# A change to a kernel

A Trainium2 kernel in raw Bass. Each change is traced through the code before it is run; then its result is given, and at the end why.

## The inputs

From the reference program:

~~~python
D_MODEL = 2048
BATCH = 1
SEQ = 256
DEPTH = 1
PLE_DIM = 256
EPS = 1e-6
N_HEADS_MLA = 16
Q_LORA = 512
KV_LORA = 512
QK_NOPE = 128
QK_ROPE = 64
V_DIM = 128
QK_DIM = QK_NOPE + QK_ROPE
ROPE_THETA = 10000.0
Q_BLOCK = 128
SSM_EXPAND = 2
D_INNER = SSM_EXPAND * D_MODEL
SSM_HEADDIM = 64
N_HEADS_SSM = D_INNER // SSM_HEADDIM
SSM_GROUPS = 8
HEADS_PER_GROUP = N_HEADS_SSM // SSM_GROUPS
D_STATE = 128
CONV_WIDTH = 4
CHUNK = 256
CONV_DIM = D_INNER + 2 * SSM_GROUPS * D_STATE
D_FF = ((8 * D_MODEL // 3 + 255) // 256) * 256
IN_SPLITS = (Q_LORA, KV_LORA, QK_ROPE, D_INNER, CONV_DIM, N_HEADS_SSM, D_MODEL, D_MODEL)
D_IN_PROJ = Q_LORA + KV_LORA + QK_ROPE + D_INNER + CONV_DIM + N_HEADS_SSM + 2 * D_MODEL
kernel_name = "hybrid_mla_ssd_gated_block"
~~~

The reference program's inputs, by name, type and shape:

~~~text
x: float32 [1, 256, 2048]
p: float32 [1, 1, 256, 256]
positions: int32 [1, 256]
mix_norm_pre: float32 [1, 2048]
mix_norm_post: float32 [1, 2048]
w_in: float32 [1, 2048, 15488]
q_norm: float32 [1, 512]
w_uq: float32 [1, 512, 3072]
kv_norm: float32 [1, 512]
w_ukv: float32 [1, 512, 4096]
conv_w: float32 [1, 4, 6144]
conv_b: float32 [1, 6144]
dt_bias: float32 [1, 64]
a_log: float32 [1, 64]
d_skip: float32 [1, 64]
ssm_norm: float32 [1, 4096]
w_attn_o: float32 [1, 2048, 2048]
w_ssm_o: float32 [1, 4096, 2048]
w_out: float32 [1, 2048, 2048]
ffn_norm_pre: float32 [1, 2048]
ffn_norm_post: float32 [1, 2048]
w_gate: float32 [1, 2048, 5632]
w_up: float32 [1, 2048, 5632]
w_down: float32 [1, 5632, 2048]
ple_norm_pre: float32 [1, 2048]
ple_norm_post: float32 [1, 2048]
w_ple_gate: float32 [1, 2048, 2048]
w_ple: float32 [1, 256, 2048]
~~~

## The kernel

This version passes the check below. Parts that the changes do not touch are left out, as marked.

~~~python
from contextlib import ExitStack
import numpy as np
import concourse.bass as bass
from concourse import mybir
F32 = mybir.dt.float32
F32R = mybir.dt.float32r
I32 = mybir.dt.int32
ALU = mybir.AluOpType
ACT = mybir.ActivationFunctionType
D_MODEL, SEQ, PLE_DIM, EPS = 2048, 256, 256, 1e-6
HEADS, Q_LORA, KV_LORA, NOPE, ROPE, VDIM = 16, 512, 512, 128, 64, 128
QK = NOPE + ROPE
SCALE = float(QK) ** -0.5
THETA = 10000.0
D_INNER, GROUPS, STATE, PDIM = 4096, 8, 128, 64
HEADS_SSM = D_INNER // PDIM
# ... lines 17 to 23 left out
C_X = C_Z + D_INNER
C_B = C_X + D_INNER
C_DT = C_X + CONV_DIM
C_GA = C_DT + HEADS_SSM
C_GS = C_GA + D_MODEL
P = 128
KT = D_MODEL // P
NEG = -1.0e30
# ... lines 32 to 38 stand in the diff
    "at": (4, 8),
    "ao": (8, 8),
    "wo": (8, 4),
    "ff": (8, 22),
    "dn": (24, 4),
    "pl": (4, 1),
    "pg": (8, 4),
# ... lines 46 to 60 left out
def build(nc, x, p_in, positions, mix_norm_pre, mix_norm_post, w_in, q_norm, w_uq, kv_norm, w_ukv,
# ... lines 62 to 64 left out
    V, S, T = nc.vector, nc.scalar, nc.tensor
# ... lines 66 to 74 left out
    END = H0 + 16384
    assert END <= 229344
    def region(start, end):
        at = [start]
# ... lines 79 to 86 left out
    cst = const("cst", [P, 384])
    ident, tri, ones, tri_ones = cst[:, 0:128], cst[:, 128:256], cst[:, 256:384], cst[:, 128:384]
# ... lines 89 to 97 left out
    kr, r_q, r_kv = keep[:, 0, :], keep[:, 1, :], keep[:, 2, :]
# ... lines 99 to 101 left out
    def at(name, shape, offset, dt=F32):
        return nc.alloc_sbuf_tensor_at(name, list(shape), dt, offset=offset)
    raw = at("raw", [P, RING, CHUNK], RAW0)
    whi = at("whi", [P, RING, CHUNK], HI0, F32R)
    wlo = at("wlo", [P, RING, CHUNK], LO0, F32R)
    u = at("u", [P, KT, 2, SEQ], U0, F32R)
    g = at("g", [P, 44, 2, SEQ], G0, F32R)
    m = at("m", [P, KT, SEQ], T0)
# ... lines 110 to 120 stand in the diff
    dsk = prep("dsk", [P, HEADS_SSM])
    d_xb, d_e, d_r, d_s, d_s2, d_q, da = (prep(n, [P, 2, HEADS_SSM])
                                          for n in ("d_xb", "d_e", "d_r", "d_s", "d_s2", "d_q", "da"))
    cumt = prep("cumt", [HEADS_SSM, SEQ])
    ssm = region(T0, END)
    acc_q = ssm("acc_q", [P, 2, SEQ])
    rs = ssm("rs", [P, 3, SEQ])
# ... lines 128 to 172 left out
    psum = nc.alloc_psum_tensor("acc", [P, 8, 512], F32)
    def bank(b):
        return psum[:, b, :]
# ... lines 176 to 180 left out
    def sem(name):
        if name not in names:
            names[name] = nc.alloc_semaphore(name)
        return names[name]
    raw_in = [sem(f"raw_in{i}") for i in range(RING)]
    w_in4 = w_in.rearrange("(q t p) n -> q p t n", t=4, p=P)
# ... lines 187 to 192 left out
    w_u4 = w_up.rearrange("(q t p) n -> q p t n", t=4, p=P)
    w_dn = w_down.rearrange("(t p) n -> p t n", p=P)
    w_pg4 = w_ple_gate.rearrange("(q t p) n -> q p t n", t=4, p=P)
# ... lines 196 to 206 stand in the diff
            if q == 0:
                return [w_in4[k][:, :, ds(it * STATE + first, STATE)] for first in (C_B, C_B + GROUPS * STATE)]
            first_col = {1: C_X, 2: C_X + 256, 3: C_Z, 4: C_Z + 256}[q]
            return [w_in4[k][:, :, ds(it * 512 + first_col, 256)]]
        if phase == "cq":
            q, k = divmod(c, 4)
            return [w_in4[k][:, :, 256 * q:256 * q + 256]]
        if phase == "so":
            if c < 4:
                return [w_in4[c][:, :, ds(it * 256 + C_GS, 256)]]
            return [w_so4[c - 4][:, :, ds(it * 256, 256)]]
        if phase == "at":
            if c < 2:
                return [w_uq2[c][:, :, ds(it * (2 * QK) + first, n)]
                        for first, n in ((0, NOPE), (QK, NOPE), (NOPE, ROPE), (QK + NOPE, ROPE))]
            return [w_ukv4[:, :, ds(it * 512 + 256 * hd + NOPE * (c - 2), NOPE)] for hd in range(2)]
        if phase == "ao":
            if c < 4:
                return [w_in4[c][:, :, ds(it * 256 + C_GA, 256)]]
            return [w_ao4[c - 4][:, :, ds(it * 256, 256)]]
        if phase == "wo":
            q, k = divmod(c, 4)
            return [w_wo4[k][:, :, ds(it * 512 + 256 * q, 256)]]
        if phase == "ff":
            return [(w_g4 if c < 4 else w_u4)[c % 4][:, :, ds(it * 256, 256)]]
        if phase == "dn":
            q, k = divmod(c, 12)
            return [w_dn[:, DN_AT[k]:DN_AT[k] + DN_KT[k], ds(it * 512 + 256 * q, 256)]]
        if phase == "pl":
# ... lines 236 to 244 stand in the diff
        if phase == "dn":
            return DN_KT[c % 12] * 256
# ... lines 247 to 253 stand in the diff
        n = n + GROUPS
        if phase == "cq" or phase == "so":
            return n
        more = 3 if c % RING < 2 else 1
        return n + more * (it + 1) if phase == "at" else n + more * PHASES["at"][1]
    ctx = ExitStack()
    block = ctx.enter_context(nc.Block())
    @block.sync
# ... lines 262 to 271 stand in the diff
        sp.dma_start(rows[0:48, 1, :], conv_b.rearrange("(t p) -> t p", p=P)).then_inc(sem("rows_in"), 16)
        sp.dma_start(rows[48:80, 1, :], ssm_norm.rearrange("(t p) -> t p", p=P)).then_inc(sem("rows_in"), 16)
        for i in range(2):
            sp.dma_start(rows[0:96, 2 + i, :],
                         conv_w[2 * i:2 * i + 2, :].rearrange("a (t p) -> (a t) p", p=P)) \
                .then_inc(sem("rows_in"), 16)
# ... lines 278 to 297 stand in the diff
                with sp.Fori(first, its) as it:
                    for c_ in range(per):
                        load(it, c_)
        out_view = out.rearrange("(b p) d -> p b d", p=P)
        for q in range(4):
            sp.wait_ge(sem("ot_ready"), 2 * q + 2)
            sp.dma_start(out_view[:, :, 512 * q:512 * q + 512],
                         ot[:, :, 512 * q:512 * q + 512]).then_inc(sem("out_done"), 16)
        sp.wait_ge(sem("out_done"), 64)
    @block.gpsimd
    def _(pool):
# ... lines 309 to 321 left out
        pool.wait_ge(sem("ssm_lo"), GROUPS + CREDIT["ssm_lo"])
        pool.dma_start(pos_i[:, :], positions.partition_broadcast(P)).then_inc(sem("pos_in"), 16)
        pool.dma_start(rope_c[:, :], rope_in).then_inc(sem("rope_in"), 16)
        pool.wait_ge(sem("chunk_done"), BASE["wo"])
# ... lines 326 to 328 left out
        pool.wait_ge(sem("chunk_done"), BASE["dn"])
        pool.dma_start(p_tok[:, :, :], p_in.rearrange("(b p) d -> p b d", p=P)).then_inc(sem("p_in"), 16)
    @block.tensor
    def _(pe):
        for name, n in CREDIT.items():
            pe.sem_inc(sem(name), n)
        def mm3(o, wh, wl, xh, xl, start, stop):
            T.matmul(o, wh, xh, start=start, stop=False, skip_group_check=True)
            T.matmul(o, wh, xl, start=False, stop=False, skip_group_check=True)
            return T.matmul(o, wl, xh, start=False, stop=stop, skip_group_check=True)
        def begin(phase, it, c):
            pe.wait_ge(sem("lo_ready"), num(phase, it, c) + 1)
        def ring(c, n):
            slot = c % RING
            return (whi[:, slot, :].rearrange("p (t n) -> p t n", n=n),
                    wlo[:, slot, :].rearrange("p (t n) -> p t n", n=n))
        def chunk(phase, it, c, banks, src, kts, start, stop, cols=256):
            begin(phase, it, c)
            wh, wl = ring(c, cols)
            for i, b in enumerate(banks):
                for j, kt in enumerate(kts):
                    if phase in ("ff", "dn"):
                        T.matmul(bank(b), wh[:, j, i * P:i * P + P], src[:, kt, :, :].rearrange("p a s -> p (a s)"),
                                 start=start and j == 0, stop=False, skip_group_check=True)
                        last = T.matmul(bank(b)[:, 0:SEQ], wl[:, j, i * P:i * P + P], src[:, kt, 0, :],
                                        start=False, stop=stop and j == len(kts) - 1, skip_group_check=True)
                        continue
                    last = mm3(bank(b)[:, 0:SEQ], wh[:, j, i * P:i * P + P], wl[:, j, i * P:i * P + P],
                               src[:, kt, 0, :], src[:, kt, 1, :],
                               start and j == 0, stop and j == len(kts) - 1)
            last.then_inc(sem("chunk_done"), 1)
        def group(phase, it, c0, banks, src, k0=0, n=4, after=None):
            for i in range(n):
# ... lines 362 to 367 stand in the diff
        for i, n in enumerate((V_KEEP, 80, 96, 96)):
# ... lines 369 to 388 stand in the diff
                last = mm3(bank(0)[:, 0:SEQ], wh[:, j, :], wl[:, j, :], u[:, kt, 0, :], u[:, kt, 1, :],
                           kt == 0, kt == KT - 1)
            last.then_inc(sem("chunk_done"), 1)
# ... lines 392 to 398 stand in the diff
            T.matmul(bank(6)[:, 0:64], tri, da[:, 0, :], start=True, stop=True)
            T.matmul(bank(6)[:, 64:128], ones, da[:, 0, :], start=True, stop=False)
            T.matmul(bank(6)[:, 64:128], tri, da[:, 1, :], start=False, stop=True).then_inc(sem("cum_mm"), 1)
            T.matmul(bank(7)[0:64, 0:SEQ], da[:, 0, :], tri_ones, start=True, stop=False)
            T.matmul(bank(7)[0:64, P:SEQ], da[:, 1, :], tri, start=False, stop=True).then_inc(sem("cum_mm"), 1)
        def ssd_step(it, c_):
# ... lines 405 to 409 left out
            if c_ in (0, 3):
                blk = c_ // 3
                if blk:
                    pe.wait_ge(sem("cbm_ev"), it)
                for t in range(4):
                    last = T.transpose(bank(7 - blk)[:, t * P:t * P + P], xs[:, t, blk * P:blk * P + P], ident)
                last.then_inc(sem("xtr_mm"), 1)
            if c_ in (5, 7, 9, 11):
# ... lines 418 to 425 left out
                T.matmul(bank(b)[:, 0:256], xdt[:, 0, p, 0:128], ea[:, 0:256], start=True, stop=False,
                         skip_group_check=True)
                T.matmul(bank(b)[:, 128:256], xdt[:, 1, p, 0:128], ea[:, 256:384], start=False, stop=False,
                         skip_group_check=True)
                T.matmul(bank(b)[:, 128:256], xdt[:, 1, p, 64:192], eb[:, 256:384], start=False, stop=False,
                         skip_group_check=True)
                T.matmul(bank(b)[:, 0:256], xdt[:, 0, p, 64:192], eb[:, 0:256], start=False, stop=True,
                             skip_group_check=True).then_inc(sem("y_mm"), 1)
            if c_ == 14:
                pe.wait_ge(sem("sq_ready"), it)
                for t in range(4):
                    last = T.matmul(bank(7)[:, 0:256], ones, sq[:, t, :], start=t == 0, stop=t == 3)
                last.then_inc(sem("ss_mm"), 1)
        def ssm_group(it):
            head = isinstance(it, int)
            for c_ in range(20):
                q, k = divmod(c_, 4)
                banks = ((4, 5), (0, 1), (2, 3), (0, 1), (2, 3))[q]
                if k == 0:
                    if q == 0 and not head:
# ... lines 446 to 462 stand in the diff
        ssm_group(0)
        with pe.Fori(1, GROUPS) as it:
            ssm_group(it)
        for c_ in range(16):
            q, k = divmod(c_, 4)
            banks = ((4, 5), (0, 1), (2, 3), (4, 5))[q]
            if k == 0 and q == 0:
                pe.wait_ge(sem("conv_done"), GROUPS * 6 - 4)
            if k == 0 and q in (1, 2):
                pe.wait_ge(sem("z_act"), GROUPS)
# ... lines 473 to 476 left out
        def so_iter(it, after=None):
# ... lines 478 to 480 left out
            if isinstance(it, int):
                pe.wait_ge(sem("ssm_lo"), GROUPS + CREDIT["ssm_lo"])
            group("so", it, 4, (2, 3), g, n=8)
        def norms_qkv(i):
            if i == 3:
                pe.wait_ge(sem("accq"), ACCQ[4])
                for k in range(2):
                    pe.wait_ge(sem("ms"), GROUPS)
# ... lines 489 to 495 left out
        T.matmul(bank(4)[:, SEQ:2 * SEQ], dupk, kr[0:64, :], start=True, stop=True).then_inc(sem("krot_mm"), 1)
        pe.wait_ge(sem("rkv_ready"), 1)
        for blk in range(2):
            last = T.transpose(bank(5)[:, blk * P:blk * P + P], r_kv[:, blk * P:blk * P + P], ident)
        last.then_inc(sem("rkvt_mm"), 1)
        with pe.Fori(1, 8) as it:
            so_iter(it)
        def attn_rot(it):
# ... lines 504 to 508 left out
            T.matmul(bank(6)[:, 0:SEQ], rotm, qp[:, :], start=True, stop=True).then_inc(sem("rot_mm"), 1)
        def attn_scores(it):
# ... lines 511 to 516 left out
            for hd in range(2):
                for q, o, n in ((0, 0, 128), (1, 128, 256)):
                    t = slice(q * P, q * P + P)
                    T.matmul(bank(4 + hd)[:, o:o + n], qn[:, hd, t], kn[:, hd, 0:n], start=True, stop=False)
                    last = T.matmul(bank(4 + hd)[:, o:o + n], qr[:, hd, t], kpe[:, 0:n], start=False, stop=True)
                last.then_inc(sem("scores_mm"), 1)
        def attn_turn(it):
            for hd in range(2):
# ... lines 525 to 530 left out
                for j in range(3):
                    last = T.transpose(bank(6 + hd)[:, j * P:j * P + P], sc[:, hd, j * P:j * P + P], ident)
                last.then_inc(sem("pt_mm"), 1)
        def attn_values(it):
# ... lines 535 to 541 left out
            last.then_inc(sem("av_mm"), 1)
# ... lines 543 to 594 left out
        for c_ in range(4):
# ... lines 596 to 599 left out
        def ao_iter(it, after=None):
# ... lines 601 to 624 left out
        def two_groups(phase, it, src, k0, free, after=None, gate=None):
# ... lines 626 to 634 left out
        def in_turns(phase, step):
            for c_ in range(8):
                k, q = divmod(c_, 2)
                if q == 0:
                    for j in (2 * k, 2 * k + 1):
# ... lines 640 to 644 left out
                        last.then_inc(sem("hss_mm"), 1)
                    pe.wait_ge(sem("u_lo"), KT * (step + 1) + 4 * k + 4)
# ... lines 647 to 649 left out
        def x_again(c_):
            if c_ in (0, 1, 4, 5):
# ... lines 652 to 655 left out
                for b in (4 + 2 * (i % 2), 5 + 2 * (i % 2)):
# ... lines 657 to 659 left out
                    for k in range(2):
                        for blk in range(2):
                            last = T.transpose(bank(b)[:, k * SEQ + blk * P:k * SEQ + blk * P + P],
                                               x_tok2[:, blk, (kt + k) * P:(kt + k) * P + P], ident)
                    last.then_inc(sem("ht_mm"), 1)
        with pe.Fori(0, 3) as it:
            two_groups("wo", it, g, 16, "wo_cp", gate=mixed_ready)
        two_groups("wo", 3, g, 16, "wo_cp", after=x_again)
        def ss_total(phase, acc, sq_t, b):
# ... lines 669 to 672 left out
            for k in range(2):
                last = T.matmul(bank(b)[:, 0:SEQ], ones, sq_t[:, k, :], start=False, stop=k == 1,
                                skip_group_check=True)
            last.then_inc(sem("tot_mm"), 1)
# ... lines 677 to 689 left out
        def dn_iter(it):
            for c_ in range(24):
# ... lines 692 to 696 left out
                if isinstance(it, int) and c_ == 12:
                    pe.wait_ge(sem("p_in"), 16)
                    for i in range(2):
                        for blk in range(2):
                            last = T.transpose(bank(4)[:, i * SEQ + blk * P:i * SEQ + blk * P + P],
                                               p_tok[:, blk, i * P:i * P + P], ident)
                    last.then_inc(sem("pt8_mm"), 1)
# ... lines 704 to 712 left out
        for c_ in range(4):
# ... lines 714 to 723 left out
        two_groups("pg", 1, u, 0, "pg_ev")
        with pe.Fori(2, 4) as it:
            two_groups("pg", it, u, 0, "pg_ev")
        ss_total("pg", acc_n, sq_n[:, 0, :, :], 4)
        for j in range(8):
# ... lines 729 to 731 left out
            for blk in range(2):
                for k in range(2):
                    last = T.transpose(bank(j)[:, blk * SEQ + k * P:blk * SEQ + k * P + P],
                                       h[:, 2 * j + k, blk * P:blk * P + P], ident)
# ... lines 736 to 745 stand in the diff
            act.wait_ge(sem("chunk_done"), num(phase, it, c_last) + 1)
        def rstd(src, tmp, name, n):
            act.wait_ge(sem(name + "_ms"), n)
# ... lines 749 to 761 stand in the diff
            for k in range(2):
# ... lines 763 to 772 stand in the diff
                                 scale=gp_main[:, 18 + t:19 + t], bias=gp_main[:, 24 + t:25 + t]) \
                                     .then_inc(sem("conv_acc"), 1)
# ... lines 775 to 781 stand in the diff
                conv_first(it, (4, 5), (4, 5))
            if c_ in (10, 14):
                i = (c_ - 10) // 4
                group_end("ssm", it, 7 + 4 * i)
                if not head:
                    act.wait_ge(sem("y_skip"), it * 4 + (2 * i - 2))
                conv_first(it, (2 * i, 2 * i + 1), (2 * i, 2 * i + 1))
            if c_ == 19:
                act.wait_ge(sem("conv_done"), it * 6 + 6)
                S.activation(xs[:, :, :], xs[:, :, :], ACT.Silu).then_inc(sem("xs_act"), 1)
        def ssm_side(it, c_):
            if c_ == 2:
                group_end("ssm", it - 1, 19)
# ... lines 795 to 801 left out
            if c_ == 14:
                act.wait_ge(sem("yz"), it * 4)
                S.activation(sq[:, :, :], z[:, :, :], ACT.Square).then_inc(sem("sq_ready"), 1)
            if c_ == 18:
# ... lines 806 to 808 left out
                S.activation(rs[:, 1, :], rs[:, 1, :], ACT.Exp, scale=-0.5).then_inc(sem("r0"), 1)
                act.wait_ge(sem("yn"), it * 4)
# ... lines 811 to 824 stand in the diff
        with act.Fori(1, GROUPS) as it:
            for c_ in range(20):
                split("ssm", it, c_)
                ssm_side(it, c_)
                ssm_main(it, c_)
        def split_c(q):
# ... lines 831 to 839 left out
            S.activation(sqc, psum[:, b:b + 2, 0:SEQ], ACT.Square).then_inc(sem("c_sq"), 1)
        for c_ in range(20):
# ... lines 842 to 849 left out
        for c_ in range(4, 12):
            split("so", 0, c_)
            if c_ == 5:
# ... lines 853 to 855 left out
                for k, r in ((0, r_q), (1, r_kv)):
                    act.wait_ge(sem("qkv_ln"), k + 1)
                    S.activation(r, r, ACT.Exp, scale=-0.5).then_inc(sem("qkv_r0"), 1)
            if c_ == 6:
                act.wait_ge(sem("ssm_lo"), GROUPS + CREDIT["ssm_lo"])
# ... lines 861 to 870 left out
        def attn_side(it, c_):
            later = not (isinstance(it, int) and it == 1)
            if c_ == 0 and later:
                for hd in range(2):
# ... lines 875 to 877 left out
                    S.activation(pt[:, hd, :], bank(6 + hd)[:, 0:384], ACT.Copy).then_inc(sem("pt_ev"), 1)
            if c_ == 1 and later:
                act.wait_ge(sem("av_mm"), it - 1)
                S.activation(g[:, bass.ds(it * 2 - 4, 2), 0, :], bank(7).rearrange("p (a s) -> p a s", a=2),
                             ACT.Copy).then_inc(sem("o_hi"), 1)
            if c_ == 3 and not (isinstance(it, int) and it > 8):
                for hd in range(2):
                    for q, o, n in ((0, 0, 128), (1, 128, 256)):
                        act.wait_ge(sem("smax"), it * 2 - 1 + hd)
                        S.activation(sc[:, hd, o:o + n], sc[:, hd, o:o + n], ACT.Exp,
                                     bias=nm[:, hd, q:q + 1], scale=SCALE,
                                     accum_out=ls[:, hd, q:q + 1]).then_inc(sem("pexp"), 1)
        for c_ in range(4):
            split("at", 0, c_)
        for c_ in range(4):
# ... lines 893 to 902 left out
        def ao_hi(it):
            act.wait_ge(sem("mixed"), it)
            S.activation(g[:, bass.ds(it * 2 + 14, 2), 0, :], prod[:, :, :], ACT.Copy).then_inc(sem("ao_hi"), 1)
        for c_ in range(8):
# ... lines 907 to 938 left out
        for c_ in range(8):
# ... lines 940 to 947 left out
        for c_ in range(4):
# ... lines 949 to 979 left out
        def ff_side(it, c_):
            if c_ == 2:
                group_end("ff", it - 1, 7)
                S.activation(ux[:, :, :], psum[:, 2:4, SEQ:2 * SEQ], ACT.Copy).then_inc(sem("ux_cp"), 1)
            if c_ == 3:
                act.wait_ge(sem("ff_prod"), it)
                S.activation(g[:, bass.ds(it * 2 - 2, 2), 0, :], fu[:, :, :], ACT.Copy).then_inc(sem("ff_hi"), 1)
# ... lines 987 to 990 left out
        for c_ in range(8):
# ... lines 992 to 1002 left out
        def dn_half(k, last_chunk, b):
            group_end("dn", *last_chunk)
            S.activation(dx[:, :, :], psum[:, b:b + 2, SEQ:2 * SEQ], ACT.Copy).then_inc(sem("dx_cp"), 1)
        def dn_square(k, tile):
            act.wait_ge(sem("dn_acc"), k + CREDIT["dn_acc"])
            act.wait_ge(sem("dn_cp"), k + 1 + CREDIT["dn_cp"])
            S.activation(sq_d[:, :, :], m[:, bass.ds(tile, 2), :], ACT.Square).then_inc(sem("dn_sq"), 1)
# ... lines 1010 to 1019 left out
        for c_ in range(24):
# ... lines 1021 to 1032 left out
        for c_ in range(4):
# ... lines 1034 to 1037 left out
        def ee_out(n):
            act.wait_ge(sem("chunk_done"), BASE["pl"] + n + 1)
            S.activation(ee[:, 4 * n:4 * n + 4, :], psum[:, 4:8, 0:SEQ], ACT.Copy).then_inc(sem("ee_ev"), 1)
        def between(j):
# ... lines 1042 to 1044 left out
            if j == 6:
                act.wait_ge(sem("chunk_done"), BASE["pg"])
# ... lines 1047 to 1050 left out
        def pg_side(k, last_chunk, b, c_, tile):
# ... lines 1052 to 1054 left out
            else:
                act.wait_ge(sem("pg_e"), k + 1)
                act.wait_ge(sem("pg_acc"), k + CREDIT["pg_acc"])
                S.activation(sq_n[:, 0, :, :], ee[:, bass.ds(tile, 2), :], ACT.Square).then_inc(sem("pg_sq"), 1)
# ... lines 1059 to 1063 left out
        for c_ in range(8):
# ... lines 1065 to 1076 left out
        rstd(keep[:, 0, :], keep[:, 1, :], "tot", 3)
        for j in range(8):
            act.wait_ge(sem("ot_mm"), j + 1)
            S.activation(ot[:, :, 2 * j * P:2 * j * P + 2 * P],
                             bank(j)[:, :].rearrange("p (b n) -> p b n", b=2), ACT.Copy) \
                                 .then_inc(sem("ot_ready"), 1)
# ... lines 1083 to 1089 stand in the diff
        def group_end(phase, it, c_last):
            dve.wait_ge(sem("chunk_done"), num(phase, it, c_last) + 1)
        def both(r):
            return r.unsqueeze(1).to_broadcast([P, 2, SEQ])
        steps = [0]
        def link(ins):
            steps[0] += 1
            ins.then_inc(sem("dve_step"), 1)
            dve.wait_ge(sem("dve_step"), steps[0])
        def newton(ms, r0, tmp, final, dst=None):
            link(V.tensor_tensor(tmp, r0, r0, ALU.mult))
            link(V.scalar_tensor_tensor(tmp, tmp, -0.5, ms, ALU.mult, ALU.mult))
            ins = V.scalar_tensor_tensor(tmp if dst is None else dst, tmp, 1.5, r0, ALU.add, ALU.mult)
            if final:
# ... lines 1104 to 1116 stand in the diff
        V.tensor_copy(pv[:, :], pv_all[:, 0:V_KEEP]).then_inc(sem("pv_kept"), 1)
        for b in range(8):
            dve.wait_ge(sem("u_hi"), 2 * b + 2)
            for k in range(2):
                kt = 2 * b + k
                V.scalar_tensor_tensor(u[:, kt, 1, :], bank(b)[:, k * SEQ:k * SEQ + SEQ],
# ... lines 1123 to 1130 stand in the diff
        V.tensor_copy(gp_taps[:, :, :, 0:4], taps[:, :, 0:32].rearrange("p a (g t) -> p a g t", t=4))
        for i in range(2):
            V.tensor_copy(gp_taps[:, :, :, 4 + i], taps[:, :, 32 + 8 * i:40 + 8 * i])
# ... lines 1134 to 1138 left out
        for i in range(2):
            half = slice(64 * i, 64 * i + 64)
            last = V.tensor_copy(gp_all[half, :, 34:38],
                                 dsk[half, :].rearrange("p (g t i) -> p g t i", t=4, i=2)[:, :, :, i])
            if i == 0:
                link(last)
        last.then_inc(sem("gp_all"), 1)
        dve.wait_ge(sem("gp_all"), 1)
# ... lines 1147 to 1153 stand in the diff
            link(V.tensor_scalar(d_r[:, :, :], d_e[:, :, :], 2.0, None, ALU.add))
            link(V.reciprocal(d_r[:, :, :], d_r[:, :, :]))
            link(V.tensor_tensor(d_s[:, :, :], d_e[:, :, :], d_r[:, :, :], ALU.mult))
            link(V.tensor_tensor(d_s2[:, :, :], d_s[:, :, :], d_s[:, :, :], ALU.mult))
            link(V.tensor_scalar(d_q[:, :, :], d_s2[:, :, :], 2.0 / 15, None, ALU.mult))
# ... lines 1159 to 1166 left out
        def conv_rest(it, pair, tiles, banks):
            for k, a in enumerate((2, 1, 0)):
                for i, (t, b) in enumerate(zip(tiles, banks)):
                    if k == 0:
                        dve.wait_ge(sem("conv_acc"), it * 6 + (2 * pair + i + 1))
                    else:
                        dve.wait_ge(sem("conv_tap"), it * 12 + (4 * pair + 2 * (k - 1) + i + 1))
                    sh = 3 - a
                    ins = V.scalar_tensor_tensor(xs[:, t, sh:SEQ], bank(b)[:, 0:SEQ - sh],
                                                 gp_main[:, 6 * a + t:6 * a + t + 1], xs[:, t, sh:SEQ],
                                                 ALU.mult, ALU.add)
                    ins.then_inc(sem("conv_done" if k == 2 else "conv_tap"), 1)
        def ssm_main(it, c_):
            if c_ == 0:
                if not isinstance(it, int):
                    dve.wait_ge(sem("conv_acc"), it * 6)
                V.tensor_copy(gp_main[:, :], gp_all[:, bass.ds(it, 1), 0:30].rearrange("p a n -> p (a n)")) \
                    .then_inc(sem("gpm"), 1)
                dve.wait_ge(sem("gpm"), it + 1)
            if c_ == 7:
                conv_rest(it, 0, (4, 5), (4, 5))
            if c_ == 11:
                conv_rest(it, 1, (0, 1), (0, 1))
            if c_ == 15:
                conv_rest(it, 2, (2, 3), (2, 3))
        def decays(it, p):
            for hd in (2 * p, 2 * p + 1):
                if hd >= 4:
                    dve.wait_ge(sem("y_mm"), it * 4 - 4 + (hd - 4) // 2 + 1)
                for blk, o, n in ((0, 0, 256), (1, 256, 128)):
                    V.tensor_scalar(e[:, hd % 4, o:o + n], cumb[:, hd, SEQ - n:SEQ], cum_g[:, blk, hd:hd + 1],
# ... lines 1198 to 1202 left out
        def x_dt(it, blk):
            dve.wait_ge(sem("xtr_mm"), it * 2 - 1 + blk)
# ... lines 1205 to 1208 left out
        def y_gate(it, p):
# ... lines 1210 to 1212 left out
            V.scalar_tensor_tensor(yb[:, p % 2, :], xs[:, p, :], gp_side[:, 4 + p:5 + p],
                                       bank(7 - p % 2)[:, 0:SEQ], ALU.mult, ALU.add).then_inc(sem("y_skip"), 1)
            dve.wait_ge(sem("y_skip"), it * 4 - 3 + p)
            V.tensor_tensor(z[:, p, :], z[:, p, :], yb[:, p % 2, :], ALU.mult).then_inc(sem("yz"), 1)
        def ssm_side(it, c_):
# ... lines 1218 to 1272 left out
            if c_ == 19:
                dve.wait_ge(sem("ssm_hi"), it)
                tiles = bass.ds(it * 4 - 4, 4)
                V.tensor_tensor(g[:, tiles, 1, :], z[:, :, :], g[:, tiles, 0, :].bitcast(F32), ALU.subtract) \
# ... lines 1277 to 1288 stand in the diff
                dve.wait_ge(sem("cumt_ev"), 1)
        with dve.Fori(1, GROUPS) as it:
            for c_ in range(20):
                split("ssm", it, c_)
                ssm_side(it, c_)
                ssm_main(it, c_)
        def split_c(q):
# ... lines 1296 to 1304 left out
            if q % 2 == 0:
                V.tensor_tensor(acc, sqc[:, 0, :], sqc[:, 1, :], ALU.add).then_inc(sem("accq"), 1)
            else:
                V.tensor_tensor(acc, acc, sqc[:, 0, :], ALU.add).then_inc(sem("accq"), 1)
                dve.wait_ge(sem("accq"), ACCQ[q] + 1)
                V.tensor_tensor(acc, acc, sqc[:, 1, :], ALU.add).then_inc(sem("accq"), 1)
        for c_ in range(20):
# ... lines 1312 to 1334 left out
        for c_ in range(4, 12):
# ... lines 1336 to 1431 left out
        for c_ in range(4):
# ... lines 1433 to 1446 left out
        for c_ in range(4):
# ... lines 1448 to 1469 left out
        for c_ in range(8):
# ... lines 1471 to 1490 left out
        for c_ in range(8):
# ... lines 1492 to 1504 left out
        for c_ in range(4):
# ... lines 1506 to 1512 left out
        def residual(step, src, w_post, w_next, extra=None):
# ... lines 1514 to 1530 left out
                        .then_inc(sem("u_lo"), 1)
# ... lines 1532 to 1572 left out
        for c_ in range(8):
# ... lines 1574 to 1596 left out
        for c_ in range(24):
# ... lines 1598 to 1611 left out
        for c_ in range(4):
# ... lines 1613 to 1641 left out
        for c_ in range(8):
# ... lines 1643 to 1657 left out
        for c_ in (0, 2, 3):
# ... lines 1659 to 1697 left out
~~~

## The check

Each version is built for the chip and then run in the instruction-level simulator with its race detector on. The run must end, and the outputs must be finite and agree with the reference within bounds. A version can fail by a data race, a semaphore race, a deadlock, NaN or inf, wrong values, a read of memory that it has not written, or a refusal by the build. The simulator fills memory that was never written with NaN and refuses most reads of bytes that still belong to an earlier tile.

## Change 1, to the kernel above

~~~diff
--- before.py
+++ after.py
@@ -32,7 +32,7 @@
 RING = 4
 CHUNK = 1024
 PHASES = {
-    "kr": (4, 1),
+    "bc": (4, 1),
     "ssm": (20, 8),
     "cq": (16, 1),
     "so": (12, 8),
@@ -110,11 +110,11 @@
     h = at("h", [P, KT, SEQ], H0)
     first = region(G0, G0 + 32 * 2048)
     x_tok = first("x_tok", [P, 2, D_MODEL])
-    xn_tok = first("xn_tok", [P, 2, D_MODEL])
     sq_tok = first("sq_tok", [P, D_MODEL])
+    dg = first("dg", [P, 2, P])
     rows = first("rows", [P, 4, P])
     pv_all = first("pv_all", [P, V_ALL])
-    st0 = first("st0", [P, 8])
+    st0 = first("st0", [P, 2, 8])
     prep = region(G0 + 32 * 2048, G0 + 36 * 2048)
     dtb = prep("dtb", [P, HEADS_SSM])
     alog = prep("alog", [P, HEADS_SSM])
@@ -196,11 +196,15 @@
     w_pl2 = w_ple.rearrange("(t p) n -> p t n", p=P)
     D_IN = w_in.shape[1]
     TURNS = ("ff", "pg")
+    def rope_dt(phase, it, c):
+        return phase == "ssm" and isinstance(it, int) and it == 0 and c < 4
     def source(phase, it, c):
         ds = bass.ds
         if phase in TURNS and isinstance(it, int):
             c = c % 2 * 4 + c // 2
-        if phase == "kr":
+        if phase == "bc":
+            return [w_in4[c][:, :, first:first + STATE] for first in (C_B, C_B + GROUPS * STATE)]
+        if rope_dt(phase, it, c):
             return [w_in4[c][:, :, first:first + 64] for first in (C_KR, C_DT)]
         if phase == "ssm":
             q, k = divmod(c, 4)
@@ -236,9 +240,8 @@
             return [w_pl2[:, :, 512 * c:512 * c + 512]]
         q, k = divmod(c, 4)
         return [w_pg4[k][:, :, ds(it * 512 + 256 * q, 256)]]
-    FIRST_COLUMN = {"so": (4,), "at": (0, 2), "ao": (4,), "wo": (0,), "ff": (0, 4), "dn": (0,), "pg": (0,)}
-    def width(phase, c):
-        if phase == "kr":
+    def width(phase, it, c):
+        if rope_dt(phase, it, c):
             return 4 * P
         if phase == "at" and c < 2:
             return 2 * 2 * QK
@@ -247,7 +250,7 @@
         return CHUNK
     def loads(phase, it, c):
         n = it * (PHASES[phase][0] // RING) + (BASE[phase] // RING + c // RING + 2)
-        if phase == "kr":
+        if phase == "bc":
             return n
         if phase == "ssm":
             return n + (it + 1)
@@ -262,10 +265,13 @@
     def _(sp):
         x_view = x.rearrange("(b p) d -> b p d", p=P)
         for b in range(2):
-            sp.dma_start(x_tok[:, b, :], x_view[b]).then_inc(sem(f"x_in{b}"), 16)
-        sp.dma_start(cst[:, :], cst_in).then_inc(sem("cst_in"), 16)
-        vec = [(mix_norm_pre, 16, 0), (mix_norm_post, 16, 16), (ffn_norm_pre, 16, 32), (ffn_norm_post, 16, 48),
-               (ple_norm_pre, 16, 64), (ple_norm_post, 16, 80), (q_norm, 4, 96), (kv_norm, 4, 100)]
+            for i in range(2):
+                cols = slice(1024 * i, 1024 * i + 1024)
+                sp.dma_start(x_tok[:, b, cols], x_view[b][:, cols]).then_inc(sem(f"x_in{b}{i}"), 16)
+        for src, o in zip(source("bc", 0, 0), (0, STATE)):
+            sp.dma_start(raw[:, 0, :].rearrange("p (t n) -> p t n", t=4)[:, :, o:o + STATE], src) \
+                .then_inc(raw_in[0], 16)
+        vec = [(ffn_norm_pre, 16, 32), (ffn_norm_post, 16, 48), (ple_norm_pre, 16, 64), (ple_norm_post, 16, 80)]
         for v, n, at_row in vec:
             sp.dma_start(rows[at_row:at_row + n, 0, :], v.rearrange("(t p) -> t p", p=P)) \
                 .then_inc(sem("rows_in"), 16)
@@ -278,20 +284,18 @@
         for phase, (per, its) in PHASES.items():
             def load(it, c):
                 slot = c % RING
-                w = width(phase, c)
+                w = width(phase, it, c)
                 parts = source(phase, it, c)
                 dst = raw[:, slot, 0:w].rearrange("p (t n) -> p t n", t=parts[0].shape[1])
-                if phase != "kr":
+                if phase != "bc":
                     sp.wait_ge(sem("lo_ready"), num(phase, it, c) - RING + 1)
-                    if c in FIRST_COLUMN.get(phase, ()):
-                        sp.sem_inc(sem("slot_free"), 1)
                 o = 0
                 for src in parts:
                     sp.dma_start(dst[:, :, o:o + src.shape[2]], src).then_inc(raw_in[slot], 16)
                     o += src.shape[2]
             first = 0
-            if its == 1 or phase in TURNS:
-                for c_ in range(per):
+            if its == 1 or phase in TURNS or phase == "ssm":
+                for c_ in range(1 if phase == "bc" else 0, per):
                     load(0, c_)
                 first = 1
             if its > 1:
@@ -362,6 +366,17 @@
                 chunk(phase, it, c0 + i, banks, src, range(k0 + 4 * i, k0 + 4 * i + 4), i == 0, i == n - 1)
                 if after:
                     after(i)
+        def x_transposed(b, blk):
+            for k in range(2):
+                kt = 2 * b + k
+                last = T.matmul(bank(b)[:, k * SEQ + blk * P:k * SEQ + blk * P + P],
+                                x_tok[:, blk, kt * P:kt * P + P], dg[:, blk, :], start=True, stop=True,
+                                skip_group_check=True)
+            if blk:
+                last.then_inc(sem("xt_mm"), 1)
+        pe.wait_ge(sem("dg_ready"), 1)
+        for b in range(7):
+            x_transposed(b, 0)
         pe.wait_ge(sem("cst_in"), 16)
         pe.wait_ge(sem("rows_in"), 12 * 16)
         at_col = 0
@@ -369,20 +384,17 @@
             last = T.transpose(bank(7)[:, at_col:at_col + n], rows[0:n, i, :], cst[0:n, 0:n])
             at_col += n
         last.then_inc(sem("pv_mm"), 1)
-        for b in range(8):
-            if b == 0:
-                pe.wait_ge(sem("xn_ready"), 2)
-            if b == 7:
-                pe.wait_ge(sem("pv_ev"), 1)
-            for k in range(2):
-                for blk in range(2):
-                    kt = 2 * b + k
-                    last = T.transpose(bank(b)[:, k * SEQ + blk * P:k * SEQ + blk * P + P],
-                                       xn_tok[:, blk, kt * P:kt * P + P], ident)
-            last.then_inc(sem("xt_mm"), 1)
+        pe.wait_ge(sem("dg_ready"), 2)
+        for b in range(7):
+            x_transposed(b, 1)
+        pe.wait_ge(sem("pv_ev"), 1)
+        x_transposed(7, 0)
+        x_transposed(7, 1)
         for c_ in range(4):
-            begin("kr", 0, c_)
-            pe.wait_ge(sem("u_lo"), max(6, 4 * c_ + 4))
+            pe.wait_ge(sem("u_lo"), max(11, 4 * c_ + 4))
+            chunk("bc", 0, c_, (4, 5), u, range(4 * c_, 4 * c_ + 4), c_ == 0, c_ == 3)
+        def rope_dt_chunk(c_):
+            begin("ssm", 0, c_)
             wh, wl = ring(c_, 128)
             for j in range(4):
                 kt = 4 * c_ + j
@@ -392,7 +404,7 @@
         def dt_by_tokens():
             pe.wait_ge(sem("kr_ev"), 1)
             for blk in range(2):
-                last = T.transpose(bank(1 + blk)[:, 0:64], kr[64:P, blk * P:blk * P + P], cst[64:P, 64:P])
+                last = T.transpose(bank(6 + blk)[:, 0:64], kr[64:P, blk * P:blk * P + P], cst[64:P, 64:P])
             last.then_inc(sem("dt_mm"), 1)
         def cum_sums():
             pe.wait_ge(sem("da_ready"), 1)
@@ -446,17 +458,19 @@
                         pe.wait_ge(sem("conv_done"), it * 6 - 4)
                     if q == 1 and head:
                         pe.wait_ge(sem("kr_ev"), 1)
-                        pe.wait_ge(sem("dt_xb"), 2)
                     if q in (1, 2) and not head:
                         pe.wait_ge(sem("z_act"), it)
                     if q == 3:
                         pe.wait_ge(sem("conv_done"), it * 6 + 4)
                     if q == 4:
                         pe.wait_ge(sem("conv_done"), it * 6 + 6)
+                if head and q == 0:
+                    rope_dt_chunk(c_)
+                    continue
                 chunk("ssm", it, c_, banks, u, range(4 * k, 4 * k + 4), k == 0, k == 3)
-                if head and c_ == 0:
+                if head and c_ == 5:
                     dt_by_tokens()
-                if head and c_ == 11:
+                if head and c_ == 13:
                     cum_sums()
                 if not head:
                     ssd_step(it, c_)
@@ -736,10 +750,15 @@
             last.then_inc(sem("ot_mm"), 1)
     @block.scalar
     def _(act):
+        S.preload_act_table_set("natural_log_exp_and_others")
+        act.dma_start(cst[:, :], cst_in).then_inc(sem("cst_in"), 16)
+        for v, n, at_row in ((mix_norm_pre, 16, 0), (mix_norm_post, 16, 16), (q_norm, 4, 96), (kv_norm, 4, 100)):
+            act.dma_start(rows[at_row:at_row + n, 0, :], v.rearrange("(t p) -> t p", p=P)) \
+                .then_inc(sem("rows_in"), 16)
         def split(phase, it, c):
-            slot, w = c % RING, width(phase, c)
+            slot, w = c % RING, width(phase, it, c)
             act.wait_ge(raw_in[slot], loads(phase, it, c) * 16)
-            if phase != "kr":
+            if phase != "bc":
                 act.wait_ge(sem("chunk_done"), num(phase, it, c) - RING + 1)
             S.activation(whi[:, slot, 0:w], raw[:, slot, 0:w], ACT.Copy).then_inc(sem("hi_ready"), 1)
         def group_end(phase, it, c_last):
@@ -749,13 +768,16 @@
             S.activation(tmp, src, ACT.Ln).then_inc(sem(name + "_ln"), 1)
             act.wait_ge(sem(name + "_ln"), n)
             S.activation(tmp, tmp, ACT.Exp, scale=-0.5).then_inc(sem(name + "_r0"), 1)
-        for b in range(2):
-            act.wait_ge(sem(f"x_in{b}"), 16)
-            S.activation(sq_tok[:, :], x_tok[:, b, :], ACT.Square, accum_out=st0[:, b:b + 1]) \
+        def x_square(b):
+            act.wait_ge(sem(f"x_in{b}0"), 16)
+            if b:
+                act.wait_ge(sem("x_ssq"), 1)
+            S.activation(sq_tok[:, 0:1024], x_tok[:, b, 0:1024], ACT.Square, accum_out=st0[:, b, 0:1]) \
                 .then_inc(sem("x_ssq"), 1)
-            if b == 0:
-                act.wait_ge(sem("x_ssq"), 1)
-        rstd(st0[:, 2:4], st0[:, 4:6], "x", 1)
+        x_square(0)
+        rstd(st0[:, 0, 2:3], st0[:, 0, 3:4], "x", 1)
+        x_square(1)
+        rstd(st0[:, 1, 2:3], st0[:, 1, 3:4], "x", 2)
         act.wait_ge(sem("pv_ev"), 1)
         for b in range(8):
             act.wait_ge(sem("xt_mm"), b + 1)
@@ -763,10 +785,8 @@
                 kt = 2 * b + k
                 S.activation(u[:, kt, 0, :], bank(b)[:, k * SEQ:k * SEQ + SEQ], ACT.Identity,
                                  scale=pv_all[:, V_MIXPRE + kt:V_MIXPRE + kt + 1]).then_inc(sem("u_hi"), 1)
-            if b in (1, 3, 5, 6):
-                split("kr", 0, (1, 3, 5, 6).index(b))
-        group_end("kr", 0, 3)
-        S.activation(kr, bank(0)[:, 0:SEQ], ACT.Copy).then_inc(sem("kr_ev"), 1)
+            if b in (0, 2, 4, 6):
+                split("bc", 0, b // 2)
         def conv_first(it, tiles, banks):
             for t, b in zip(tiles, banks):
                 S.activation(xs[:, t, :], bank(b)[:, 0:SEQ], ACT.Identity,
@@ -775,7 +795,7 @@
         def ssm_main(it, c_):
             head = isinstance(it, int)
             if c_ == 6:
-                group_end("ssm", it, 3)
+                group_end(*(("bc", 0, 3) if head else ("ssm", it, 3)))
                 act.wait_ge(sem("gpm"), it + 1)
                 if not head:
                     act.wait_ge(sem("cb_mm"), it)
@@ -811,14 +831,17 @@
                 S.activation(g[:, bass.ds(it * 4 - 4, 4), 0, :], z[:, :, :], ACT.Copy).then_inc(sem("ssm_hi"), 1)
         for c_ in range(20):
             split("ssm", 0, c_)
-            if c_ == 2:
+            if c_ == 7:
+                group_end("ssm", 0, 3)
+                S.activation(kr, bank(0)[:, 0:SEQ], ACT.Copy).then_inc(sem("kr_ev"), 1)
+            if c_ == 10:
                 act.wait_ge(sem("dt_xb"), 2)
                 S.activation(d_e[:, :, :], d_xb[:, :, :], ACT.Abs).then_inc(sem("dt_abs"), 1)
                 act.wait_ge(sem("heads_in"), 48)
                 S.activation(alog[:, :], alog[:, :], ACT.Exp).then_inc(sem("a_exp"), 1)
                 act.wait_ge(sem("dt_abs"), 1)
                 S.activation(d_e[:, :, :], d_e[:, :, :], ACT.Exp, scale=-1.0).then_inc(sem("dt_exp"), 1)
-            if c_ == 15:
+            if c_ == 17:
                 act.wait_ge(sem("cum_mm"), 2)
                 S.activation(cumt[:, :], bank(7)[0:64, 0:SEQ], ACT.Copy).then_inc(sem("cumt_ev"), 1)
             ssm_main(0, c_)
@@ -1083,7 +1106,7 @@
     @block.vector
     def _(dve):
         def split(phase, it, c):
-            slot, w = c % RING, width(phase, c)
+            slot, w = c % RING, width(phase, it, c)
             dve.wait_ge(sem("hi_ready"), num(phase, it, c) + 1)
             V.tensor_tensor(wlo[:, slot, 0:w], raw[:, slot, 0:w], whi[:, slot, 0:w].bitcast(F32), ALU.subtract) \
                 .then_inc(sem("lo_ready"), 1)
@@ -1104,13 +1127,19 @@
                 ins.then_inc(sem(final), 1)
             else:
                 link(ins)
-        dve.wait_ge(sem("x_ssq"), 2)
-        V.tensor_scalar(st0[:, 2:4], st0[:, 0:2], 1.0 / D_MODEL, EPS, ALU.mult, ALU.add).then_inc(sem("x_ms"), 1)
-        dve.wait_ge(sem("x_r0"), 1)
-        newton(st0[:, 2:4], st0[:, 4:6], st0[:, 6:8], None)
         for b in range(2):
-            V.tensor_scalar(xn_tok[:, b, :], x_tok[:, b, :], st0[:, 6 + b:7 + b], None, ALU.mult) \
-                .then_inc(sem("xn_ready"), 1)
+            dve.wait_ge(sem(f"x_in{b}1"), 16)
+            link(V.tensor_tensor_reduce(out=sq_tok[:, 1024:2048], in0=x_tok[:, b, 1024:2048],
+                                        in1=x_tok[:, b, 1024:2048], scale=1.0, scalar=EPS * D_MODEL,
+                                        op0=ALU.mult, op1=ALU.add, accum_out=st0[:, b, 1:2]))
+            dve.wait_ge(sem("x_ssq"), b + 1)
+            V.tensor_scalar(st0[:, b, 2:3], st0[:, b, 0:1], st0[:, b, 1:2], 1.0 / D_MODEL, ALU.add, ALU.mult) \
+                .then_inc(sem("x_ms"), 1)
+            dve.wait_ge(sem("x_r0"), b + 1)
+            newton(st0[:, b, 2:3], st0[:, b, 3:4], st0[:, b, 4:5], None)
+            if b == 0:
+                dve.wait_ge(sem("cst_in"), 16)
+            V.tensor_scalar(dg[:, b, :], ident, st0[:, b, 4:5], None, ALU.mult).then_inc(sem("dg_ready"), 1)
         dve.wait_ge(sem("pv_mm"), 1)
         V.tensor_copy(pv_all[:, :], bank(7)[:, 0:V_ALL]).then_inc(sem("pv_ev"), 1)
         dve.wait_ge(sem("pv_ev"), 1)
@@ -1123,8 +1152,8 @@
                                            pv_all[:, V_MIXPRE + kt:V_MIXPRE + kt + 1],
                                            u[:, kt, 0, :].bitcast(F32), ALU.mult, ALU.subtract) \
                                                .then_inc(sem("u_lo"), 1)
-            if b in (2, 4, 6, 7):
-                split("kr", 0, (2, 4, 6, 7).index(b))
+            if b in (0, 2, 4, 6):
+                split("bc", 0, b // 2)
         link(V.memset(xdt[:, :, :, 64:128], 0.0))
         taps = pv_all[:, V_TAP:V_ALL].rearrange("p (a n) -> p a n", a=4)
         gp_taps = gp_all[:, :, 0:24].rearrange("p g (a t) -> p a g t", t=6)
@@ -1147,7 +1176,7 @@
         def prepare_dt():
             dve.wait_ge(sem("dt_mm"), 1)
             for blk in range(2):
-                V.tensor_tensor(d_xb[:, blk, :], bank(1 + blk)[:, 0:64], dtb[:, :], ALU.add) \
+                V.tensor_tensor(d_xb[:, blk, :], bank(6 + blk)[:, 0:64], dtb[:, :], ALU.add) \
                     .then_inc(sem("dt_xb"), 1)
         def softplus():
             dve.wait_ge(sem("dt_exp"), 1)
@@ -1277,12 +1306,12 @@
                     .then_inc(sem("ssm_lo"), 1)
         for c_ in range(20):
             split("ssm", 0, c_)
-            if c_ == 1:
+            if c_ == 9:
                 prepare_dt()
-            if c_ == 4:
+            if c_ == 12:
                 softplus()
             ssm_main(0, c_)
-            if c_ == 15:
+            if c_ == 17:
                 dve.wait_ge(sem("cum_mm"), 1)
                 V.tensor_copy(cum_tok[:, :, :].rearrange("p b h -> p (b h)"), bank(6)[:, 0:128]) \
                     .then_inc(sem("cum_ev"), 1)
~~~

### Trace

**Step 1. The diff in order.**
- PHASES: `kr` becomes `bc` (4, 1).
- Region `first`: `xn_tok` goes, `dg` [P,2,P] comes, `st0` becomes [P,2,8].
- `rope_dt`, `source`, `width`, `loads`: `bc` carries group 0's B and C columns, and ssm it=0 c<4 carries rope and dt.
- SP: x arrives in four parts (`x_in{b}{i}`), `bc` chunk 0 is loaded early, four vectors stay, `slot_free` goes, and ssm it=0 is unrolled.
- PE: `x_transposed` by diagonal matmul into banks 0-7. `bc` goes to banks 4, 5 behind `u_lo >= max(11, ...)`, rope to bank 0, dt to banks 6, 7; `dt_by_tokens` and `cum_sums` move.
- ACT: table preload, five DMAs, `x_square`, `bc` splits, moved `kr_ev`, dt and cumt work.
- DVE: `tensor_tensor_reduce`, `dg`, `bc` splits, moved dt work.

**Step 2. DMA counts.** `loads("bc",0,c)` = 2, so the wait is 32 against two parts. For ssm it=0 c=0 the result is 3+1 = 4, and 2+2 parts have gone to the slot. For c=4 it is 5, after one more. For it=1 c=0 it is 5+3+2 = 10, against 2+2+4+2 = 10. `bc` chunk 0 is loaded once, since the later loop begins at 1. `rows_in`: ACT 4, SP vectors 4, conv_b and ssm_norm 2, conv_w 2; 12 matches `12 * 16`. These agree.

**Step 3. `slot_free`.** No printed line waits on it. Several gpsimd lines are left out, so this rests on the printed ones.

**Step 4. Shapes.** `bc` has width 1024 = 4 x 256, filled by two 128-column parts. Rope has width 512 = 4 x 128, filled by two 64-column parts; `ring(c_, 128)` reads j = 0..3 only, which is the filled part.

**Step 5. Statistics.** Is every `st0` byte written before it is read? ACT writes `[b,0]` and raises `x_ssq`. DVE writes `[b,1]` through `link`, waits `x_ssq >= b+1`, writes `[b,2]` and raises `x_ms`. ACT's Ln and Exp fill `[b,3]`, and DVE waits `x_r0 >= b+1`. If `scalar` seeds the sum, the value is (sum + EPS·2048)/2048, which is the mean plus EPS. The two engines use different halves of `sq_tok`; ACT's second write waits `x_ssq >= 1`, DVE's follows a `link`. The pointer scalar is fp32 [P,1] and the other scalar is immediate, which the Trainium skill's Vector page allows.

**Step 6. Diagonal matmul.** `lhsT` is x_tok [token, feature] and `rhs` is dg [token, token], so the output is [feature, token] scaled by rstd. `dg_ready >= 1` follows both `x_in01` and ACT's use of `x_in00`; 2 covers block 1. DVE waits `cst_in` before reading `ident`. The second block's `start=True` clears bits, not the data of block 0, as the PSUM page states. Bank 7 is rewritten only after `pv_ev`. `xt_mm` rises in bank order 0..6, then 7. ACT's wait for `xt_mm` 8 also puts later writes of `g` behind the last x_tok read.

**Step 7. Start-up cycles.** ACT does the `bc` split after b=0, 2, 4, 6, and DVE splits at the same b, each after its `u_hi` wait. PE needs DVE's `pv_ev` only after both dg blocks. No cycle appears.

**Step 8. Are banks 4 and 5 free when `bc` starts?** The wait is `pe.wait_ge(sem("u_lo"), max(11, 4 * c_ + 4))`. DVE raises `u_lo` once per kt, and kt = 2b+k. Bank 4 holds kt 8 and 9 (counts 9, 10). Bank 5 holds kt 10 and 11 (counts 11, 12).

For c=0 the threshold is max(11, 4) = 11. That says kt=10 is finished, while kt=11 still reads `bank(b)[:, k * SEQ:k * SEQ + SEQ]` with b=5, k=1, columns 256:512. After the wait PE writes `bank(4)[:, 0:256]`, then `bank(5)[:, 0:256]`.

The bytes are disjoint: kt=10 held columns 0:256 and is covered. The bank and the quadrants are the same, though.

**Step 9. Does another wait order that pair?** For c=0 `begin` asks `lo_ready >= 1`, raised by DVE's split after b=0, before kt=11. For c=1 the threshold is max(11, 8) = 11 and `lo_ready >= 2` comes from the split after b=2. Only c=2 asks for 12. ACT's reads of bank 5 are covered, since DVE waited `u_hi >= 12` before kt=10. So the kt=11 read is ordered neither before nor after the first bank-5 writes of chunk 0.

Twelve matmuls into bank 4 come first and will probably outlast kt=11 in time, but no semaphore says so. The PSUM page counts a TensorE write against a VectorE read in one bank and quadrant as a collision even at disjoint columns, and tells kernels to guard by bank. The kernel's own habit agrees: DVE waits for both of ACT's reads of bank b before its first read there. This is a PSUM bank conflict without an edge.

**Step 10. Rope and dt banks.** `bc` c=3 waits `u_lo >= 16`, so banks 0, 6 and 7 are free for later work. Rope writes bank 0. ACT copies it at c=7 after chunk_done 8, and PE waits `kr_ev` before q=1 overwrites banks 0, 1. dt goes to banks 6, 7 after chunk 5. `cum_sums` rewrites them behind `da_ready`, and ACT's `dt_exp` behind `dt_xb >= 2` puts DVE's reads earlier. That closes the dropped `dt_xb` wait on PE.

**Step 11. Moved work and deadlock.** ACT split 7 needs chunk_done 8, rope's last, with no dependence on `kr_ev`. DVE c=9 waits `dt_mm`, which PE issues after chunk 5; that needs only splits up to 5 and `kr_ev`. ACT c=10 waits `dt_xb` from DVE c=9. DVE c=12 waits `dt_exp` from ACT c=10. PE's `cum_sums` after chunk 13 follows DVE c=12. ACT split 17 needs chunk_done 18, which is chunk 13, then `cum_mm`. PE chunk 12 waits conv_done 4 from DVE c=11, and chunk 16 waits 6 from DVE c=15. All make progress. The wait that guards group 1's first bank-7 write is left out.

**Step 12. Weighing.** Counts, shapes, values and progress hold on the printed lines. One fault stands: a threshold of 11 where bank 5 is drained only at 12. The forecast is a bank-level race on bank 5 between PE's first `bc` group and DVE's kt=11 read. The doubt is whether the detector judges that pair by bank and ordering, or by bytes and actual overlap; either of the latter would let the version pass.

Verdict before the run: it fails with a data race (chance of passing: 34 in 100).

### Result

The version failed with a data race.

~~~text
PsumBankConflict: PSUM bank conflict (core 0): PE WRITE(acc) and the earlier DVE READ(acc) both use PSUM bank 5, partitions 0-31, and nothing orders them: the earlier instruction is DVE instruction #31 and engine PE is only synchronized with DVE instructions through #30.
Prior Instruction I-8747 : DVE TensorScalarPtr out=[dt.float32r@u_64_set+5888:[[8192, 128], [1, 256]]] in=[dt.float32@acc_set+2816:[[4096, 128], [1, 256]], dt.float32@pv_all_72_set+11:[[376, 128], [1, 1]], dt.float32@u_64_set+5632:[[8192, 128], [1, 256]]] op0=AluOpType.mult reverse0=False op1=AluOpType.subtract reverse1=False apply_transpose=False is_tensor_scalar_addr=False is_scalar_tensor_tensor=True is_tensor_tensor_scan=False negate_second_output=False  update:S[u_lo]++1
Current Instruction I-1243 :  PE Matmult out=[dt.float32@acc_set+2560:[[4096, 128], [1, 256]]] in=[dt.float32r@u_64_set:[[8192, 128], [1, 256]], dt.float32r@whi_62_set+128:[[4096, 128], [1, 128]]] start_tensor_calc=True stop_tensor_calc=False tile_size=(128, 128) tile_position=(0, 0) 
~~~

## Trying a fix

Steps 8 and 9 found this fault. DVE instruction #31, reading acc+2816, is the `kt = 11` read of bank 5, columns 256:512; PE's Matmult at acc+2560 is chunk 0's first write there. The threshold of 11 stops at `kt = 10`; a repair that keeps banks 4 and 5 has to wait for 12.

~~~diff
--- before.py
+++ after.py
@@ -392,5 +392,5 @@
         x_transposed(7, 1)
         for c_ in range(4):
-            pe.wait_ge(sem("u_lo"), max(11, 4 * c_ + 4))
+            pe.wait_ge(sem("u_lo"), max(12, 4 * c_ + 4))
             chunk("bc", 0, c_, (4, 5), u, range(4 * c_, 4 * c_ + 4), c_ == 0, c_ == 3)
         def rope_dt_chunk(c_):
~~~

With 12, both DVE reads of bank 5 come before PE's first `bc` write, and ACT's reads come earlier still through `u_hi`. Chunks 2 and 3 keep their thresholds. DVE reaches `u_lo` 12 at b=5, needing only `xt_mm` and ACT's split after b=4, which waits on no `bc` chunk, so no cycle arises. The risk left is a second fault that this one hid, perhaps in the moved dt and cumulative-sum work or on left-out lines. Chance of passing: 80 in 100.

The patched version passed the check.

The pass confirms that 12 orders the `kt = 11` read before the first bank-5 write, and that no second fault stops the check; the patched version was not run on a chip. The patch cures the fault. It gives up the overlap of chunk 0's bank-4 matmuls with that read. The forecast's "needing only `xt_mm` and ACT's split" is false: `dve.wait_ge(sem("u_hi"), 2 * b + 2)` and `pv_ev` are needed too.

## Why change 1 failed

The deciding rule is the Trainium skill's on its PSUM page: two engines in one bank and quadrant at once collide, disjoint columns included, with an error status and wrong data. A chip would be harmed if the accesses overlap; whether they do in time is not run. Before the change the first chunks wrote bank 0 behind `max(6, 4 * c_ + 4)`, while bank 0's DVE reads end at count 2.

The trace in hindsight. Steps 8 and 9 decided it: 11 covers kt=10, "while kt=11 still reads" bank 5.

Recounted and holding: 2, 4, 5 and 10 loads in step 2, thresholds 11, 11 and 12 in steps 8 and 9, chunk_done 8 and 18 in steps 10 and 11.

Step 3 ("No printed line waits on it") rested on the printed lines, with several gpsimd lines left out; the patched version ran to the end without `slot_free`, so no wait on it blocks the run. Step 5 left the meaning of `scalar` conditional; the patched version's values agree with the reference within bounds, which fits its reading but does not isolate it. Step 9's "will probably outlast" is a timing guess, not measured. Step 12's doubt is settled: the checker judges by bank and ordering. The trace named no second fault, and the patched version showed none.

To carry over. When a change sends a matmul group to PSUM banks that another engine is still draining, convert the semaphore threshold into the last read of each bank in the quadrants about to be written, whichever columns that read takes. Here bank 5 needed 12 and the wait gave 11.
